# A change to a kernel

A Trainium2 kernel in raw Bass. Each change is traced through the code before it is run; then its result is given, and at the end why.

## The inputs

From the reference program:

~~~python
D_MODEL = 1024
BATCH = 1
SEQ = 256
DEPTH = 2
Q_BLOCK = 128
NEG_INF = -1e30
FORCE_SEL = 1e9
EPS = 1e-6
NSA_HEADS = 8
NSA_KV_GROUPS = 2
NSA_HPG = NSA_HEADS // NSA_KV_GROUPS
NSA_HEAD_DIM = 64
CMP_LEN = 32
CMP_STRIDE = 16
CMP_RATIO = CMP_LEN // CMP_STRIDE
CMP_HIDDEN = 128
SLC_BLOCK = 64
SLC_RATIO = SLC_BLOCK // CMP_STRIDE
SLC_TOPK = 16
SLC_LOCAL = 2
WINDOW = 512
MLA_HEADS = 8
MLA_Q_RANK = 256
MLA_KV_RANK = 128
MLA_NOPE_DIM = 64
MLA_ROPE_DIM = 32
MLA_QK_DIM = MLA_NOPE_DIM + MLA_ROPE_DIM
MLA_V_DIM = 64
ROPE_THETA = 10000.0
FOX_HEADS = 8
FOX_HEAD_DIM = 64
REL_BUCKETS = 32
REL_MAX_DIST = 128
N_BRANCHES = 3
N_GROUPS = 4
EXPERTS_PER_GROUP = 8
N_EXPERTS = N_GROUPS * EXPERTS_PER_GROUP
TOP_K_IN_GROUP = 2
EXPERT_DIM = 256
MOE_CHUNK = 128
NSA_Q_W = NSA_HEADS * NSA_HEAD_DIM
NSA_KV_W = 3 * 2 * NSA_KV_GROUPS * NSA_HEAD_DIM
NSA_G_W = 3 * NSA_HEADS
FOX_QKV_W = 3 * FOX_HEADS * FOX_HEAD_DIM
MERGE_W = N_BRANCHES * D_MODEL
D_IN = sum(IN_SPLITS)
~~~

The reference program's inputs, by name, type and shape:

~~~text
x: float32 [1, 256, 1024]
positions: int32 [1, 256]
rel_bias: float32 [32, 8]
norm_attn: float32 [2, 1024]
w_in: float32 [2, 1024, 6336]
b_merge: float32 [2, 3072]
cmp_pe: float32 [2, 32, 64]
cmp_k_w1: float32 [2, 2048, 128]
cmp_k_b1: float32 [2, 128]
cmp_k_w2: float32 [2, 128, 64]
cmp_v_w1: float32 [2, 2048, 128]
cmp_v_b1: float32 [2, 128]
cmp_v_w2: float32 [2, 128, 64]
mla_q_norm: float32 [2, 256]
mla_kv_norm: float32 [2, 128]
mla_w_uq: float32 [2, 256, 768]
mla_w_uk: float32 [2, 128, 512]
mla_w_uv: float32 [2, 128, 512]
fox_b_f: float32 [2, 8]
w_o_nsa: float32 [2, 512, 1024]
w_o_mla: float32 [2, 512, 1024]
w_o_fox: float32 [2, 512, 1024]
w_out: float32 [2, 1024, 1024]
norm_ffn: float32 [2, 1024]
moe_w_grp: float32 [2, 1024, 4]
moe_b_grp: float32 [2, 4]
moe_w_router: float32 [2, 1024, 32]
moe_b_router: float32 [2, 32]
moe_w_gate: float32 [2, 32, 1024, 256]
moe_w_up: float32 [2, 32, 1024, 256]
moe_w_down: float32 [2, 32, 256, 1024]
norm_final: float32 [1024]
~~~

## The kernel

This version passes the check below. Parts that the changes do not touch are left out, as marked.

~~~python
from contextlib import ExitStack
import numpy as np
import concourse.bass as bass
from concourse import mybir
from concourse.alu_op_type import AluOpType as ALU
F32 = mybir.dt.float32
I32 = mybir.dt.int32
U32 = mybir.dt.uint32
ACT = mybir.ActivationFunctionType
AX = mybir.AxisListType
ENG = mybir.EngineType
P = 128
D = 1024
T = 256
NT = T // P
DEPTH = 2
KD = D // P
EPS = 1e-6
BIG = 1e30
H = 8
DH = 64
NQ = H * DH
QK = 96
ROPE = 32
HALF = ROPE // 2
CMP = 16
NCMP = T // CMP - 1
HID = 128
NE = 32
NG = 4
F = 256
CAP = 32
NGRP = NE // 4
PASSES = T // CAP
SLOTS = 12
SLOT = 2048
ATT_LOADS = 36
LOADS = ATT_LOADS + 12 * NGRP
AHEAD = 5
TURNS = LOADS // SLOTS
assert LOADS % SLOTS == 0 and ATT_LOADS % SLOTS == 0
C_NQ, C_KC, C_KS, C_KW, C_G = 0, 512, 768, 1024, 1280
C_FQ, C_FK, C_FV, C_FF, C_MG = 1720, 2232, 2744, 3256, 3264
M_CQ, M_CKV, M_KR, M_FF, M_W = 24, 280, 408, 440, 448
L_MPA, L_MPB, L_NQ, L_KC, L_KS, L_KW, L_FQ, L_FK, L_FV, L_UQ, L_MRG, L_OUT = 0, 1, 2, 4, 5, 6, 7, 9, 11, 13, 14, 32
K_ID, K_TRI, K_ONES, K_STRICT, K_IOTA, K_HM, K_OK, K_MASK, K_INV, K_GRP, K_W = (
    0, 128, 256, 384, 512, 576, 584, 616, 872, 888, 920)
OH_W = 384
# ... lines 49 to 64 left out
    def onehot(dist, masked):
        n = np.maximum(dist, 0)
        ratio = np.log(np.maximum(n, 1).astype(np.float32) / np.float32(16)) / np.float32(np.log(8.0))
        large = 16 + (ratio.astype(np.float32) * np.float32(16)).astype(np.int32)
        b = np.where(n < 16, n, np.minimum(large, 31))
        o = np.zeros((33,) + dist.shape, np.float32)
        for i in range(32):
            o[i] = (b == i) & ~masked
        o[32] = masked
        return o
# ... lines 75 to 81 left out
class Chain:
    def __init__(self, eng, sem):
        self.eng, self.sem, self.n = eng, sem, 0
    def __call__(self, ins):
        ins.then_inc(self.sem, 1)
        self.n += 1
        return self.n
    def sync(self, n=None):
        self.eng.wait_ge(self.sem, self.n if n is None else n)
def bc(ap, shape):
    while len(ap.shape) < len(shape):
        ap = ap.unsqueeze(len(ap.shape))
    return ap.broadcast_to(list(shape))
def build(nc, A, out):
    with ExitStack() as ctx:
        program(nc, A, out, ctx)
def program(nc, A, out, ctx):
    def sb(name, shape, dt=F32):
        return ctx.enter_context(nc.sbuf_tensor(name, shape, dt))
    def sem(name):
        return ctx.enter_context(nc.semaphore(name))
    bank = [ctx.enter_context(nc.psum_tensor(f"bank{i}", [P, 512], F32)) for i in range(8)]
# ... lines 104 to 109 left out
    AW = 24448
    arena = sb("arena", [P, AW])
    ident = cst[:, K_ID:K_ID + P]
    table = nc.dram_tensor("bias_table", [H, P, OH_W], F32, kind="Internal").ap()
    def region(at, *dims):
        n = int(np.prod(dims))
        assert at + n <= AW, (at, n)
        v = arena[:, at:at + n]
        if len(dims) == 2:
            v = v.rearrange("p (a b) -> p a b", b=dims[1])
        if len(dims) == 3:
            v = v.rearrange("p (a b c) -> p a b c", b=dims[1], c=dims[2])
        if len(dims) == 4:
            v = v.rearrange("p (a b c d) -> p a b c d", b=dims[1], c=dims[2], d=dims[3])
        return v
    def tiny(at, *dims):
        n = int(np.prod(dims))
        v = small[:, at:at + n]
        assert at + n <= 700
        if len(dims) == 2:
            v = v.rearrange("p (a b) -> p a b", b=dims[1])
        if len(dims) == 3:
            v = v.rearrange("p (a b c) -> p a b c", b=dims[1], c=dims[2])
        return v
# ... lines 134 to 136 left out
    mixT = region(2048, KD, T)
# ... lines 138 to 159 left out
    uv = region(19840, NQ)
    oT = region(21376, 3, 4, T)
    cw1k = region(20352, 16, HID)
    kcp = region(23424, 2, 3, P)
# ... lines 164 to 170 left out
    mexp = region(15232, 4, T)
    mtmp = region(16768, 2, T)
    otmp = region(22400, 512)
    h2 = region(2048, NT, D)
# ... lines 175 to 177 left out
    XT = region(14848, 2, KD, P)
# ... lines 179 to 228 left out
    def csem(name):
        first[name] = sem(name)
        return first[name]
    s_small = csem("small_loaded")
    s_cw1 = csem("compress_w_loaded")
# ... lines 234 to 267 left out
    s_ln = csem("forget_softplus")
    s_gz = csem("gelu_exp_wanted")
    s_gexp = csem("gelu_exp")
    s_sx = csem("cmp_exp_wanted")
    s_sexp = csem("cmp_exp")
    s_pz = csem("pe_block_zeroed")
    s_lf = csem("log_forget_ready")
    s_fb = csem("cum_forget_psum")
    s_fbe = csem("cum_forget_read")
    s_hc = csem("hidden_psum")
    s_hid = csem("hidden_ready")
    s_kv = csem("compressed_psum")
    s_kcT = csem("compressed_ready")
    s_sc = csem("cmp_scores_psum")
    s_pc = csem("cmp_probs_ready")
    s_pct = csem("cmp_probsT_psum")
    s_pcT = csem("cmp_probsT_ready")
    s_oc = csem("cmp_out_psum")
    s_oce = csem("cmp_out_read")
    s_qk = csem("scores_psum")
    s_max = csem("scores_shifted")
    s_exp = csem("probs_ready")
    s_pt = csem("probsT_psum")
    s_ptd = csem("probsT_by_vector")
    s_pta = csem("probsT_by_scalar")
    s_pv = csem("values_summed")
    s_oe = csem("branch_out_read")
    s_ot = csem("outT_psum")
    s_oTe = csem("outT_read_by_vector")
    s_oTa = csem("outT_read_by_scalar")
    s_mg = csem("merge_psum")
    s_mge = csem("merge_exp")
    s_mgd = csem("merge_read")
    s_op = csem("out_projected")
    s_ope = csem("out_added")
    s_wr = csem("router_w_loaded")
    s_lg = csem("logits_psum")
    s_rx = csem("router_exp_wanted")
    s_rxe = csem("router_exp")
    s_sel = csem("selected")
    s_rk = csem("ranks_psum")
    s_S = csem("selection_ready")
    s_sw = csem("weighted_selection")
    s_st = csem("selectionT_psum")
    s_std = csem("selectionT_read_by_vector")
    s_sta = csem("selectionT_read_by_scalar")
    s_yz = csem("zeros_ready")
    s_xg = csem("gathered_psum")
    s_xge = csem("gathered_read")
    s_gu = csem("gate_up_psum")
    s_ge = csem("gate_exp")
    s_hd = csem("expert_hidden")
    s_hdt = csem("expert_hiddenT_psum")
    s_hde = csem("expert_hiddenT_ready")
    s_y = csem("expert_out_psum")
    s_ye = csem("expert_out_read")
    s_dc2 = csem("vector_loop_steps")
    s_scat = csem("group_scattered")
    s_acc = csem("experts_summed")
    s_acd = csem("sum_read_by_vector")
    s_aca = csem("sum_read_by_scalar")
# ... lines 329 to 337 left out
    ALL = [ENG.DVE, ENG.Activation, ENG.PE, ENG.Pool, ENG.SP]
    def w_in_cols(layer, c0, n):
        return A["w_in"][layer].rearrange("(p k) c -> p k c", k=KD)[:, :, c0:c0 + n]
    def slot_cols(n, w):
        return ring[:, n % SLOTS, 0:KD * w].rearrange("p (k c) -> p k c", k=KD)
    def attention_load(sp, layer, n):
        done = landed[n % SLOTS]
        def whole(src, w=256):
            sp.dma_start(slot_cols(n, w), src).then_inc(done, 16)
        if n == L_MPA:
            whole(w_in_cols(layer, C_G, 256))
        elif n == L_MPB:
            sp.dma_start(slot_cols(n, 192)[:, :, 0:184], w_in_cols(layer, C_G + 256, 184)).then_inc(done, 16)
            sp.dma_start(slot_cols(n, 192)[:, :, 184:192], w_in_cols(layer, C_FF, 8)).then_inc(s_mpb, 16)
        elif n in (L_NQ, L_NQ + 1):
            whole(w_in_cols(layer, C_NQ + 256 * (n - L_NQ), 256))
        elif n in (L_KC, L_KS, L_KW):
            whole(w_in_cols(layer, {L_KC: C_KC, L_KS: C_KS, L_KW: C_KW}[n], 256))
        elif n < L_UQ:
            b = {0: C_FQ, 1: C_FK, 2: C_FV}[(n - L_FQ) // 2]
            whole(w_in_cols(layer, b + 256 * ((n - L_FQ) % 2), 256))
        elif n == L_UQ:
            sp.dma_start(ring[:, n % SLOTS, 0:1536],
                         A["mla_w_uq"][layer].rearrange("(p j) c -> p (j c)", j=2)).then_inc(done, 16)
            sp.dma_start(ring[:, n % SLOTS, 1536:2048], A["mla_w_uk"][layer]).then_inc(s_uk, 16)
        elif n < L_OUT:
            half, i = divmod(n - L_MRG, 9)
            if 3 <= i < 6:
                w = A[("w_o_nsa", "w_o_mla", "w_o_fox")[i - 3]][layer].rearrange("(c p) n -> p c n", c=4)
                sp.dma_start(ring[:, n % SLOTS, :].rearrange("p (c n) -> p c n", c=4),
                             w[:, :, 512 * half:512 * half + 512]).then_inc(done, 16)
            else:
                q, b = i // 6, i % 3
                whole(w_in_cols(layer, C_MG + b * D + 512 * half + 256 * q, 256))
        else:
            i = n - L_OUT
            whole(A["w_out"][layer].rearrange("(k p) n -> p k n", k=KD)[:, :, 256 * i:256 * i + 256])
    def expert_load(sp, layer, e, i, slot, done):
        if i < 2:
            src = A["moe_w_gate" if i == 0 else "moe_w_up"][layer, e].rearrange("(p k) f -> p (k f)", k=KD)
        else:
            src = A["moe_w_down"][layer, e].rearrange("(p j) n -> p (j n)", j=2)
        sp.dma_start(slot, src).then_inc(done, 16)
    GROUP = [(e, m) for e in range(4) for m in (0, 1)] + [(e, 2) for e in range(4)]
# ... lines 382 to 392 left out
    with nc.Block() as block:
        @block.sync
        def _(sp):
            sp.dma_start(x[:, :, :], A["x"][0].rearrange("(t p) d -> p t d", p=P)).then_inc(u_ld, 16)
            sp.dma_start(cst[:, :], A["shape_c"]).then_inc(u_ld, 16)
            for n in range(AHEAD):
                attention_load(sp, 0, n)
        @block.gpsimd
        def _(pool):
            pool.memset(small[32:33, 0:H], -BIG).then_inc(u_ms, 1)
            pool.wait_ge(u_ms, 1)
            pool.memset(rexp, -0.5)
        @block.tensor
        def _(pe):
            pe.wait_ge(u_ld, 96)
            pe.wait_ge(u_ms, 1)
            pe.matmul(bank[0][0:H, 0:OH_W], rbe, ohs[:, 0:OH_W], start=True, stop=True).then_inc(u_pe, 1)
            for t in range(NT):
                for n in range(16):
                    c = OH_W + (t * 16 + n) * P
                    last = pe.matmul(bank[1][:, (t * 16 + n) * H:(t * 16 + n + 1) * H], ohs[:, c:c + P], rbe,
                                     start=True, stop=True)
            last.then_inc(u_pe, 1)
        @block.scalar
        def _(act):
            act.dma_start(small[0:32, 0:H], A["rel_bias"]).then_inc(u_ld, 16)
            for t in range(NT):
                act.dma_start(pos_i[:, t:t + 1], A["positions"][0, t * P:(t + 1) * P].rearrange("(p o) -> p o", o=1))\
                   .then_inc(u_ld, 16)
            act.dma_start(ohs, A["shape_oh"]).then_inc(u_ld, 16)
            act.wait_ge(u_cp, 1)
            act.dma_start(table, tabs.unsqueeze(1).broadcast_to([H, P, OH_W])).then_inc(u_tb, 16)
            act.wait_ge(u_sn, 1)
            act.activation(trig[:, :, :, :], ang[:, 4:6, :].rearrange("p a (t i) -> p a t i", t=NT), ACT.Sin)
        @block.vector
        def _(dve):
# ... lines 429 to 438 left out
            MAGIC = float(1.5 * 2 ** 23)
            TWO_PI = 2 * np.pi
            HI, MID = 6.28125, 0.0019340515136718750
            LO = float(TWO_PI - HI - MID)
# ... lines 443 to 467 left out
    def norm_scalar(act):
        for t in range(NT):
            act.activation(hA[:, t, :], x[:, t, :], ACT.Square, accum_out=ss[:, t:t + 1]).then_inc(s_ss, 1)
    def picked(t):
        return Ssel[:, t, 0:NGRP, :].rearrange("p i (e c) -> p (i e) c", e=4)
    def norm_pool(pool, g, use):
        pool.wait_ge(s_ss, NT * (use + 1))
        g(pool.tensor_scalar(ss[:, 2:4], ss[:, 0:2], 1.0 / D, EPS, ALU.mult, ALU.add))
        g.sync()
        pool.tensor_tensor(rstd[:, 0:2], ss[:, 2:4], rexp[:, 0:2], ALU.pow).then_inc(s_rstd, 1)
    def norm_vector(dve, use):
        dve.wait_ge(s_rstd, use + 1)
        for t in range(NT):
            dve.tensor_scalar(hA[:, t, :], x[:, t, :], rstd[:, t:t + 1], None, ALU.mult).then_inc(s_h, 1)
    def norm_tensor(pe, use):
        pe.wait_ge(s_h, NT * (use + 1))
        for r in range(4):
            for j in range(2):
                for t in range(NT):
                    last = pe.transpose(bank[r][:, j * T + t * P:j * T + t * P + P],
                                        hA[:, t, 2 * r + j::KD], ident)
            last.then_inc(s_ht, 1)
    def norm_ready(pe, k, use):
        pe.wait_ge(s_hTa if (k // 2) % 2 else s_hTd, 2 * use + k // 4 + 1)
    def norm_read_vector(dve, gain, use):
        for r in (0, 2):
            dve.wait_ge(s_ht, 4 * use + r + 1)
            dve.tensor_tensor(hT[:, 2 * r:2 * r + 2, :], bank[r][:, :].rearrange("p (j t) -> p j t", j=2),
                              bc(gain[:, 2 * r:2 * r + 2], [P, 2, T]), ALU.mult).then_inc(s_hTd, 1)
    def norm_read_scalar(act, gain, use):
        for r in (1, 3):
            act.wait_ge(s_ht, 4 * use + r + 1)
            for j in range(2):
                last = act.activation(hT[:, 2 * r + j, :], bank[r][:, j * T:(j + 1) * T], ACT.Copy,
                                      scale=gain[:, 2 * r + j:2 * r + j + 1])
            last.then_inc(s_hTa, 1)
    JOBS = L_UQ
    UNITS = 16
    FOX, MLA, SLC, WIN = range(4)
    def jobs_read(pe, n):
        pe.wait_ge(s_eva if n % 2 else s_evd, n // 2 + 1)
    def score_cols(u, t, half):
        return (u // 2) * 8 + t * 4 + (u % 2) * 2 + half
    def seg(t):
        return (0, P) if t == 0 else (P, P + T)
    with nc.Fori(0, DEPTH) as layer:
        def ring_wait(eng, n):
            eng.wait_ge(landed[n % SLOTS], (layer * TURNS + (n // SLOTS + 1)) * 16)
        with nc.Block() as block:
            @block.sync
            def _(sp):
# ... lines 519 to 521 left out
                for n in range(SLOTS, ATT_LOADS + SLOTS):
# ... lines 523 to 528 left out
                    elif m < L_OUT:
                        half, i = divmod(m - L_MRG, 9)
                        sp.wait_ge(s_mg, 12 * half + (4 if i < 3 else 10) + i % 3)
                    else:
                        sp.wait_ge(s_op, m - L_OUT + 1)
# ... lines 534 to 539 left out
                    if m == L_UQ:
                        sp.wait_ge(u_tb, 16)
                        sp.wait_ge(s_max, 4)
                        sp.dma_start(bias8, bass.AP(table.tensor, P - 1, [[OH_W - 1, P], [P * OH_W, H], [1, T]]))\
                          .then_inc(s_bias, 16)
# ... lines 545 to 560 left out
            def _(pe):
# ... lines 562 to 564 left out
                pe.transpose(bank[4][:, 32:48], stage_pe[0:16, :], ident[0:16, 0:16]).then_inc(s_prep, 1)
                def columns(dst, weight):
                    for k in range(KD):
                        last = pe.matmul(dst, weight(k), hT[:, k, :], start=(k == 0), stop=(k == KD - 1))
                    return last
                def rows(dst, t, weight):
                    for k in range(KD):
                        last = pe.matmul(dst, hT[:, k, t * P:(t + 1) * P], weight(k),
                                         start=(k == 0), stop=(k == KD - 1))
                    return last
                for n in range(JOBS):
                    ring_wait(pe, n)
                    if n == L_MPB:
                        pe.wait_ge(s_mpb, (layer + 1) * 16)
# ... lines 579 to 591 left out
                    for a in range(2):
                        if n in (L_NQ, L_NQ + 1, L_KC) or L_FQ <= n < L_FV:
                            last = columns(b[:, a, :], lambda k: w[:, k, a * P:(a + 1) * P])
                        elif n in (L_KS, L_KW):
                            if a == 0:
                                last = columns(b[:, 0, :], lambda k: w[:, k, 0:P])
                            else:
                                for t in range(NT):
                                    last = rows(b[:, 1, t * P:(t + 1) * P], t, lambda k: w[:, k, P:2 * P])
                        else:
                            wide = 192 if n == L_MPB else 256
                            last = rows(b[:, a, 0:wide], a, lambda k: w[:, k, 0:wide])
                    last.then_inc(s_proj, 1)
                pe.wait_ge(s_cw1, 32)
                pe.wait_ge(s_evd, L_KC // 2 + 1)
                for kv, w in enumerate((cw1k, cw1v)):
                    dst = bank[4][:, 64 * kv:64 * kv + 45].rearrange("p (g n) -> p g n", g=3)
                    for m in range(16):
# ... lines 610 to 625 left out
                pe.matmul(bank[7][:, 64:128], hvr, w2v, start=True, stop=True).then_inc(s_kv, 1)
                ring_wait(pe, L_UQ)
                pe.wait_ge(s_uk, (layer + 1) * 16)
                pe.wait_ge(s_latT, 2)
# ... lines 630 to 632 left out
                for i in range(4):
                    t, hf = divmod(i, 2)
                    for j in range(2):
                        last = pe.matmul(bank[i][:, 0:384], cqT[:, j, t * P:(t + 1) * P],
# ... lines 637 to 691 left out
                def operands(u):
                    br, c = divmod(u, 4)
                    for half in range(2):
                        r = slice(DH * half, DH * half + DH)
                        h = 2 * c + half
                        if br == FOX:
                            yield half, fqT[r, c, :], fkT[r, c, :], [fv[:, t, DH * h:DH * h + DH] for t in range(NT)]
                        elif br == MLA:
                            yield half, mqT[0:QK, h, :], mkT[0:QK, h, :], [mv[:, t, DH * h:DH * h + DH] for t in range(NT)]
                        else:
                            g = slice(DH * (c // 2), DH * (c // 2) + DH)
                            yield half, nqT[r, c, :], nkT[br - SLC][r, c // 2, :], [nv[:, t, br - SLC, g] for t in range(NT)]
                def scores(u):
                    if u >= 2:
                        pe.wait_ge(s_max, u - 1)
                    for t in range(NT):
                        for half, q, k, _v in operands(u):
                            lo, hi = seg(t)
                            last = pe.matmul(bank[2 * (u % 2) + half][:, lo:hi], q[:, t * P:(t + 1) * P],
                                             k[:, 0:hi - lo], start=True, stop=True)
                    last.then_inc(s_qk, 1)
                def turn(u):
                    pe.wait_ge(s_exp, u + 1)
                    if u:
                        pe.wait_ge(s_ptd, u)
                        pe.wait_ge(s_pta, u)
                    for half in range(2):
                        for i in range(3):
                            last = pe.transpose(bank[4 + half][:, i * P:(i + 1) * P],
                                                prob[:, u % 2, half, i * P:(i + 1) * P], ident)
                        last.then_inc(s_pt, 1)
                def values(u):
                    pe.wait_ge(s_ptd, u + 1)
                    pe.wait_ge(s_pta, u + 1)
                    g = u // 2
                    if u % 2 == 0 and g >= 2:
                        pe.wait_ge(s_oe, g - 1)
                    o = bank[6 + g % 2][:, :].rearrange("p (t i d) -> p t i d", t=NT, i=4)
                    for half, _q, _k, v in operands(u):
                        i = (u % 2) * 2 + half
                        pt = probT[:, u % 2, half, :]
                        pe.matmul(o[:, 0, i, :], pt[:, 0:P], v[0], start=True, stop=True)
                        pe.matmul(o[:, 1, i, :], pt[:, P:2 * P], v[0], start=True, stop=False)
                        last = pe.matmul(o[:, 1, i, :], pt[:, 2 * P:3 * P], v[1], start=False, stop=True)
                    last.then_inc(s_pv, 1)
                pe.wait_ge(s_mqte, 4)
                pe.wait_ge(s_fbe, 4)
                pe.wait_ge(s_oce, 2)
                scores(0)
                scores(1)
                for u in range(UNITS):
                    if u + 2 < UNITS:
                        scores(u + 2)
                    turn(u)
                    if u >= 1:
                        values(u - 1)
                values(UNITS - 1)
                pe.wait_ge(s_oe, 8)
                for i in range(6):
                    src = (on_, om_, of_)[i // 2]
                    for a in range(2):
                        c = 2 * (i % 2) + a
                        for t in range(NT):
                            last = pe.transpose(bank[i][:, (a * NT + t) * P:(a * NT + t + 1) * P],
                                                src[:, t, c * P:(c + 1) * P], ident)
                    last.then_inc(s_ot, 1)
                pe.wait_ge(s_oTe, 3)
                pe.wait_ge(s_oTa, 3)
                for q in range(24):
                    m, b = divmod(q, 3)
                    half = m // 4
                    lo, lm = L_MRG + 9 * half + 3 + b, L_MRG + 9 * half + 6 * ((m // 2) % 2) + b
                    if m % 4 == 0:
                        ring_wait(pe, lo)
                    if m % 2 == 0:
                        ring_wait(pe, lm)
                    if q >= 4:
                        pe.wait_ge(s_mgd, q - 3)
                    wm = slot_cols(lm, 256)
                    wo = ring[:, lo % SLOTS, :].rearrange("p (c n) -> p c n", c=4)
                    columns(bank[q % 4][:, 0:T], lambda k: wm[:, k, (m % 2) * P:(m % 2 + 1) * P])
                    for c in range(4):
                        last = pe.matmul(bank[q % 4][:, T:2 * T], wo[:, c, (m % 4) * P:(m % 4 + 1) * P],
                                         oT[:, b, c, :], start=(c == 0), stop=(c == 3))
                    last.then_inc(s_mg, 1)
                pe.wait_ge(s_mgd, 24)
                for i in range(4):
                    ring_wait(pe, L_OUT + i)
                    w = slot_cols(L_OUT + i, 256)
                    for t in range(NT):
                        for k in range(KD):
                            last = pe.matmul(bank[4 + i][:, t * T:(t + 1) * T], mixT[:, k, t * P:(t + 1) * P],
                                             w[:, k, :], start=(k == 0), stop=(k == KD - 1))
                    last.then_inc(s_op, 1)
            @block.scalar
            def _(act):
                s = Chain(act, s_ach)
                norm_scalar(act)
                small_loads = [
                    (g_att, A["norm_attn"][layer].rearrange("(p k) -> p k", k=KD)),
                    (g_ffn, A["norm_ffn"][layer].rearrange("(p k) -> p k", k=KD)),
                    (g_q, A["mla_q_norm"][layer].rearrange("(p k) -> p k", k=2)),
                    (g_kv, A["mla_kv_norm"][layer].rearrange("(p k) -> p k", k=1)),
                    (b1[:, 0:1], A["cmp_k_b1"][layer].rearrange("(p k) -> p k", k=1)),
                    (b1[:, 1:2], A["cmp_v_b1"][layer].rearrange("(p k) -> p k", k=1)),
                    (bf, A["fox_b_f"][layer].partition_broadcast(P)),
                    (stage_b[0:24, :], A["b_merge"][layer].rearrange("(c p) -> c p", p=P)),
                    (stage_pe[0:16, :], A["cmp_pe"][layer].rearrange("(m a) d -> m (a d)", a=2)),
                ]
                for dst, src in small_loads:
                    act.dma_start(dst, src).then_inc(s_small, 16)
                act.dma_start(cw1k, A["cmp_k_w1"][layer].rearrange("(m p) h -> p m h", p=P), max_dma_last_dim=512).then_inc(s_cw1, 16)
                act.dma_start(cw1v, A["cmp_v_w1"][layer].rearrange("(m p) h -> p m h", p=P), max_dma_last_dim=512).then_inc(s_cw1, 16)
# ... lines 805 to 810 left out
                def read(n, dst, src):
                    act.wait_ge(s_proj, n + 1)
                    act.activation(dst, src, ACT.Copy).then_inc(s_eva, 1)
                two = lambda b: b[:, :].rearrange("p (a c) -> p a c", a=2)
                read(1, mp[:, :, 256:448], two(bank[1])[:, :, 0:192])
                act.wait_ge(s_evd, 1)
                act.wait_ge(s_eva, 1)
                for t in range(NT):
                    act.activation(of_[:, t, 0:256], mp[:, t, M_CQ:M_CKV], ACT.Square,
                                   accum_out=ss[:, 4 + t:5 + t]).then_inc(s_lss, 1)
                    act.activation(of_[:, t, 256:384], mp[:, t, M_CKV:M_KR], ACT.Square,
                                   accum_out=ss[:, 6 + t:7 + t]).then_inc(s_lss, 1)
                read(3, nqT[:, 2:4, :], two(bank[3]))
                act.activation(ng, mp[:, :, 0:24], ACT.Exp, scale=-1.0).then_inc(s_gx, 1)
                act.wait_ge(s_z, 1)
# ... lines 826 to 829 left out
                for g in range(2):
                    for half in range(2):
                        act.activation(nkT[0][DH * half:DH * half + DH, g, :], bank[1][DH * g:DH * g + DH, 0:T], ACT.Copy)
                act.activation(nv[:, :, 0, :], two(bank[1])[:, 1, :].rearrange("p (t d) -> p t d", t=NT), ACT.Copy)\
                   .then_inc(s_eva, 1)
                read(7, fqT[:, 0:2, :], two(bank[3]))
                read(9, fkT[:, 0:2, :], two(bank[1]))
                read(11, fv[:, :, 0:256], two(bank[3]))
                act.wait_ge(s_gz, 1)
                act.activation(cmpt[:, 2, :], cmpt[:, 1, :], ACT.Exp, scale=-2 * 0.7978845608028654)\
# ... lines 840 to 843 left out
                act.activation(mkT[DH:QK, :, :], bank[6][0:ROPE, T:2 * T].unsqueeze(1).broadcast_to([ROPE, H, T]),
                               ACT.Copy).then_inc(s_kr, 1)
                for i in range(4):
                    act.wait_ge(s_mk, i + 1)
                    act.activation(mkT[0:DH, 2 * i:2 * i + 2, :],
                                   bank[5 + i % 2][0:DH, :].rearrange("p (a t) -> p a t", a=2), ACT.Copy)\
                       .then_inc(s_mke, 1)
                for t in range(NT):
                    act.wait_ge(s_mv, t + 1)
                    act.activation(mv[:, t, :], bank[(4, 7)[t]][:, :], ACT.Copy).then_inc(s_mve, 1)
                act.wait_ge(s_sx, 1)
                act.activation(pc, pc, ACT.Exp, scale=0.125).then_inc(s_sexp, 1)
                for i in range(4):
                    act.wait_ge(s_mqt, i + 1)
                    act.activation(mqT[0:QK, 2 * i:2 * i + 2, :],
                                   bank[i][0:QK, :].rearrange("p (a t) -> p a t", a=2), ACT.Copy)\
                       .then_inc(s_mqte, 1)
                for u in range(UNITS + 1):
                    if u < UNITS:
                        scale = QK ** -0.5 if u // 4 == MLA else DH ** -0.5
                        act.wait_ge(s_max, u + 1)
                        for half in range(2):
                            for t in range(NT):
                                lo, hi = seg(t)
                                c = score_cols(u, t, half)
                                pr = prob[:, u % 2, half, lo:hi]
                                last = act.activation(pr, pr, ACT.Exp, scale=scale, bias=mx[:, c:c + 1],
                                                      accum_out=sm[:, c:c + 1])
                        last.then_inc(s_exp, 1)
                    if u >= 1:
                        act.wait_ge(s_pt, 2 * u)
                        if u >= 3:
                            act.wait_ge(s_pv, u - 2)
                        act.activation(probT[:, (u - 1) % 2, 1, :], bank[5][:, 0:384], ACT.Copy)\
                           .then_inc(s_pta, 1)
                for i in (1, 3, 5):
                    act.wait_ge(s_ot, i + 1)
                    act.activation(oT[:, i // 2, 2:4, :], two(bank[i]), ACT.Copy).then_inc(s_oTa, 1)
                for q in range(24):
                    m, b = divmod(q, 3)
                    act.wait_ge(s_mg, q + 1)
                    if q >= 4:
                        act.wait_ge(s_mgd, q - 3)
                    act.activation(mexp[:, q % 4, :], bank[q % 4][:, 0:T], ACT.Exp, scale=-1.0,
                                   bias=nbm[:, b * KD + m:b * KD + m + 1]).then_inc(s_mge, 1)
            @block.vector
            def _(dve):
                s = Chain(dve, s_dch)
                two = lambda b: b[:, :].rearrange("p (a c) -> p a c", a=2)
                norm_vector(dve, 0)
                dve.wait_ge(s_small, 9 * 16)
                norm_read_vector(dve, g_att, 0)
                dve.wait_ge(s_prep, 1)
                dve.wait_ge(s_pz, 1)
                dve.tensor_scalar(nbm, bank[4][:, 0:24], -1.0, None, ALU.mult)
                for kv in range(2):
                    last = dve.tensor_copy(kcp[:, kv, 2, 0:16], bank[4][:, 32:48])
                s(last)
                def read(n, dst, src):
                    dve.wait_ge(s_proj, n + 1)
                    dve.tensor_copy(dst, src).then_inc(s_evd, 1)
                read(0, mp[:, :, 0:256], two(bank[0]))
                read(2, nqT[:, 0:2, :], two(bank[2]))
                dve.wait_ge(s_eva, 1)
                z = lft[:, 0, :].rearrange("p (t h) -> p t h", t=NT)
                s(dve.tensor_tensor(z, mp[:, :, M_FF:M_W], bf.unsqueeze(1).broadcast_to([P, NT, H]), ALU.add))
                s.sync()
                s(dve.tensor_scalar(lft[:, 2, :], lft[:, 0, :], -1.0, None, ALU.mult))
                s.sync()
                dve.tensor_tensor(lft[:, 1, :], lft[:, 0, :], lft[:, 2, :], ALU.max).then_inc(s_z, 1)
                dve.wait_ge(s_lrstd, 2)
# ... lines 915 to 919 left out
                prod = [krt[:, i, :].rearrange("p (t c) -> p t c", t=NT) for i in range(4)]
                for i, (a, b) in enumerate(((k1, cos), (k2, sin), (k1, sin), (k2, cos))):
                    s(dve.tensor_tensor(prod[i], a, b, ALU.mult))
                s.sync()
# ... lines 924 to 926 left out
                for par in range(2):
                    for g in range(2):
                        last = dve.tensor_copy(kcp[DH * par:DH * par + DH, :, g, :],
                                               two(bank[L_KC % 4])[DH * g:DH * g + DH, :, par::2])
                last.then_inc(s_evd, 1)
                dve.wait_ge(s_gx, 1)
# ... lines 933 to 941 left out
                for g in range(2):
                    for half in range(2):
                        dve.tensor_copy(nkT[1][DH * half:DH * half + DH, g, :], bank[2][DH * g:DH * g + DH, 0:T])
                dve.tensor_copy(nv[:, :, 1, :], two(bank[2])[:, 1, :].rearrange("p (t d) -> p t d", t=NT))\
                   .then_inc(s_evd, 1)
                read(8, fqT[:, 2:4, :], two(bank[0]))
                read(10, fkT[:, 2:4, :], two(bank[2]))
                read(12, fv[:, :, 256:512], two(bank[0]))
                Z, Q, E = cmpt[:, 0, :], cmpt[:, 1, :], cmpt[:, 2, :]
                Zb = Z.rearrange("p (v g n) -> p v g n", v=2, g=2)
# ... lines 952 to 967 left out
                dve.wait_ge(s_latp, 1)
                dve.tensor_tensor(cqT, two(bank[5]), bc(g_q, [P, 2, T]), ALU.mult).then_inc(s_latT, 1)
                dve.tensor_scalar(ckvT, bank[6][:, 0:T], g_kv, None, ALU.mult).then_inc(s_latT, 1)
                dve.wait_ge(s_gexp, 1)
# ... lines 972 to 985 left out
                for i in range(4):
                    t, hf = divmod(i, 2)
                    dve.wait_ge(s_mq, i + 1)
                    s(dve.tensor_copy(qtm[:, t, 384 * hf:384 * hf + 384], bank[i][:, 0:384]))
                s.sync()
                qv = qtm.rearrange("p t (h d) -> p t h d", h=H)
                prod = [qrt[:, i, :].rearrange("p (t h c) -> p t h c", t=NT, h=H) for i in range(4)]
                for i, (lo, tr) in enumerate(((DH, 0), (DH + HALF, 1), (DH, 1), (DH + HALF, 0))):
                    for t in range(NT):
                        s(dve.tensor_tensor(prod[i][:, t], qv[:, t, :, lo:lo + HALF],
                                            trig[:, tr, t, :].unsqueeze(1).broadcast_to([P, H, HALF]), ALU.mult))
                s.sync()
# ... lines 998 to 1031 left out
                for i in range(4):
                    dve.wait_ge(s_fb, i + 1)
                    b = two(bank[(4, 7)[i % 2]])
                    mask = cst[:, K_MASK:K_MASK + T].unsqueeze(1).broadcast_to([P, 2, T])
                    dve.scalar_tensor_tensor(out=bias8[:, 2 * i:2 * i + 2, :], in0=b, scalar=-8.0, in1=mask,
# ... lines 1037 to 1046 left out
                def shifted(u):
                    br, c = divmod(u, 4)
                    dve.wait_ge(s_qk, u + 1)
                    if u == 0:
# ... lines 1051 to 1055 left out
                    for half in range(2):
                        h = 2 * c + half
                        for t in range(NT):
                            lo, hi = seg(t)
                            if br == MLA:
                                b = cst[:, K_MASK + P * (1 - t):K_MASK + T]
                            elif t == 1:
                                b = bias8[:, h, :]
                            else:
                                b = bias0[:, h, :] if br == FOX else bias8[:, h, P:T]
                            col = score_cols(u, t, half)
                            last = dve.tensor_tensor_reduce(
                                out=prob[:, u % 2, half, lo:hi], in0=bank[2 * (u % 2) + half][:, lo:hi], in1=b,
                                scale=1.0, scalar=-3e38, op0=ALU.add, op1=ALU.max, accum_out=mx[:, col:col + 1])
                            s(last)
                    s.sync()
                    m = mx[:, 8 * (u // 2):8 * (u // 2) + 8].rearrange("p (t v s) -> p t v s", t=NT, s=2)[:, :, u % 2, :]
                    scale = QK ** -0.5 if br == MLA else DH ** -0.5
                    dve.tensor_scalar(m, m, -scale, None, ALU.mult).then_inc(s_max, 1)
                def read_out(g):
                    br, gg = divmod(g, 2)
                    dve.wait_ge(s_pv, 2 * g + 2)
                    r = coef[:, 8 * g:8 * g + 8]
                    s(dve.reciprocal(r, sm[:, 8 * g:8 * g + 8]))
                    s.sync()
                    if br >= SLC:
                        for t in range(NT):
                            rt = r[:, 4 * t:4 * t + 4].rearrange("p (c s) -> p c s", s=2)
                            s(dve.tensor_tensor(rt, rt, gates[:, t, 2 * gg:2 * gg + 2, :, br - SLC + 1], ALU.mult))
                        s.sync()
                    o = bank[6 + g % 2][:, :].rearrange("p (a d) -> p a d", d=DH)
                    acc = (of_, om_, on_, on_)[br][:, :, 256 * gg:256 * gg + 256]
                    if br < SLC:
                        dst = acc.rearrange("p t (i d) -> p t i d", d=DH)
                        for t in range(NT):
                            last = dve.tensor_tensor(dst[:, t], o[:, 4 * t:4 * t + 4, :],
                                                     bc(r[:, 4 * t:4 * t + 4], [P, 4, DH]), ALU.mult)
                        last.then_inc(s_oe, 1)
                    else:
                        s(dve.tensor_tensor(otmp.rearrange("p (a d) -> p a d", d=DH), o, bc(r, [P, 8, DH]), ALU.mult))
                        s.sync()
                        dve.tensor_tensor(acc, acc, otmp.rearrange("p (t c) -> p t c", t=NT), ALU.add)\
                           .then_inc(s_oe, 1)
                        dve.wait_ge(s_oe, g + 1)
                for u in range(UNITS + 2):
                    if u < UNITS:
                        shifted(u)
                    if 1 <= u <= UNITS:
                        dve.wait_ge(s_pt, 2 * u - 1)
                        if u >= 3:
                            dve.wait_ge(s_pv, u - 2)
                        dve.tensor_copy(probT[:, (u - 1) % 2, 0, :], bank[4][:, 0:384]).then_inc(s_ptd, 1)
                    if u >= 3 and u % 2 == 1:
                        read_out((u - 3) // 2)
                for i in (0, 2, 4):
                    dve.wait_ge(s_ot, i + 1)
                    dve.tensor_copy(oT[:, i // 2, 0:2, :], two(bank[i])).then_inc(s_oTe, 1)
                for q in range(24):
                    m, b = divmod(q, 3)
                    e = mexp[:, q % 4, :]
                    dve.wait_ge(s_mge, q + 1)
                    s(dve.tensor_scalar(e, e, 1.0, None, ALU.add))
                    s.sync()
                    s(dve.reciprocal(e, e))
                    s.sync()
                    if b == 0:
                        dve.tensor_tensor(mixT[:, m, :], e, bank[q % 4][:, T:2 * T], ALU.mult).then_inc(s_mgd, 1)
                    else:
                        s(dve.tensor_tensor(mtmp[:, q % 2, :], e, bank[q % 4][:, T:2 * T], ALU.mult))
                        s.sync()
                        dve.wait_ge(s_mgd, q)
                        dve.tensor_tensor(mixT[:, m, :], mixT[:, m, :], mtmp[:, q % 2, :], ALU.add).then_inc(s_mgd, 1)
                for i in range(4):
                    dve.wait_ge(s_op, i + 1)
                    xi = x[:, :, 256 * i:256 * i + 256]
                    dve.tensor_tensor(xi, xi, two(bank[4 + i]), ALU.add)
        with nc.Block() as block:
            def got(eng, j, slot):
                eng.wait_ge(landed[slot], (layer * TURNS + j + (ATT_LOADS // SLOTS + 1)) * 16)
            @block.sync
            def _(sp):
                sp.dma_start(wrt[:, :, 0:NG], A["moe_w_grp"][layer].rearrange("(p k) g -> p k g", k=KD)).then_inc(s_wr, 16)
                sp.dma_start(wrt[:, :, NG:], A["moe_w_router"][layer].rearrange("(p k) g -> p k g", k=KD)).then_inc(s_wr, 16)
                sp.dma_start(rb[:, 0:NG], A["moe_b_grp"][layer].partition_broadcast(P)).then_inc(s_wr, 16)
                sp.dma_start(rb[:, NG:], A["moe_b_router"][layer].partition_broadcast(P)).then_inc(s_wr, 16)
                with sp.Fori(0, NGRP - 1) as j:
                    for i, (e, m) in enumerate(GROUP):
                        if i == 0:
                            sp.wait_ge(s_gu, j + 1)
                        if i == 8:
                            sp.wait_ge(s_y, j * 2 + 2)
                        expert_load(sp, layer, j * 4 + (4 + e), m, ring[:, i, :], landed[i])
                with sp.If(layer < DEPTH - 1):
                    sp.wait_ge(s_gu, NGRP)
                    for n in range(AHEAD):
                        attention_load(sp, DEPTH - 1, n)
            @block.gpsimd
            def _(pool):
                g = Chain(pool, s_gc2)
                norm_pool(pool, g, 1)
                pool.wait_ge(s_rstd, 2)
                g(pool.memset(Ssel[:, :, NGRP, :], 0.0))
                g.sync()
                g(pool.memset(STw[:, 0, :], 0.0))
                g.sync()
                pool.memset(ysb, 0.0).then_inc(s_yz, 1)
                for t in range(NT):
                    pool.wait_ge(s_S, t + 1)
                    pool.tensor_tensor(Sw[:, t], picked(t), bc(Wsel[:, t, :], [P, NE, CAP]), ALU.mult).then_inc(s_sw, 1)
            @block.tensor
            def _(pe):
# ... lines 1167 to 1187 left out
                def gather(sel):
                    for half in range(2):
                        b = bank[7 - half]
                        for a in range(4):
                            for t in range(NT):
                                last = pe.matmul(b[:, a * P:(a + 1) * P], h2[:, t, 4 * half + a::KD], sel(t),
                                                 start=(t == 0), stop=(t == NT - 1))
                        last.then_inc(s_xg, 1)
                pe.wait_ge(s_S, 2)
                gather(lambda t: Ssel[:, t, 0, :])
                for i in range(4):
                    t, r = divmod(i, 2)
                    pe.wait_ge(s_sw, t + 1)
                    if i >= 2:
                        pe.wait_ge(s_std if i % 2 == 0 else s_sta, (i - 2) // 2 + 1)
                    for a in range(4):
                        last = pe.transpose(bank[4 + i % 2][:, a * P:(a + 1) * P],
# ... lines 1205 to 1209 left out
                def scatter(q, rhs):
                    for m in range(KD):
                        last = pe.matmul(bank[m // 2][:, (m % 2) * T:(m % 2 + 1) * T], ysb[:, q, m * P:(m + 1) * P], rhs,
                                         start=False, stop=False, skip_group_check=True)
                    return last
                with pe.Fori(0, NGRP // 2) as j:
                    for q in range(2):
# ... lines 1217 to 1227 left out
                        pe.wait_ge(s_ye, j * 4 + 2 * q)
                        gather(lambda t: Ssel[:, t, j * 2 + (q + 1), :])
                        pe.wait_ge(s_hd, j * 2 + (q + 1))
                        for a in range(2):
# ... lines 1232 to 1257 left out
            def _(act):
# ... lines 1259 to 1264 left out
                for i in (1, 3):
                    t, r = divmod(i, 2)
                    act.wait_ge(s_st, i + 1)
                    act.activation(STw[:, 1 + 4 * r:5 + 4 * r, t * P:(t + 1) * P],
                                   bank[5][:, :].rearrange("p (a c) -> p a c", a=4), ACT.Copy).then_inc(s_sta, 1)
                act.wait_ge(s_yz, 1)
                with act.Fori(0, NGRP // 2) as j:
# ... lines 1272 to 1365 left out
                def gathered(half, q):
                    dve.tensor_tensor(XT[:, q, 4 * half:4 * half + 4, :], bank[7 - half][:, :].rearrange("p (a c) -> p a c", a=4),
                                      bc(g_ffn[:, 4 * half:4 * half + 4], [P, 4, P]), ALU.mult).then_inc(s_xge, 1)
# ... lines 1369 to 1404 left out
        with nc.If(over > 0):
            (o_sel, o_xg, o_xge, o_gu, o_ge, o_hd, o_hdt, o_hde, o_y, o_ye, o_st, o_wt, o_wte, o_sum) = s_o
            over_sems = range(s_ow.num, s_o[-1].num + 1)
            XO = XT[:, 0, :, 0:CAP]
# ... lines 1409 to 1411 left out
                    def _(dve):
                        dve.tensor_scalar(Rk, Rk, -float(CAP), None, ALU.add)
# ... lines 1414 to 1416 left out
                        def _(sp):
                            for i in range(3):
                                expert_load(sp, layer, ex, i, ovw[:, i, :], s_ow)
# ... lines 1420 to 1452 left out
                        def _(act):
                            act.wait_ge(o_gu, 1)
                            act.activation(hid[0:CAP, 0, :], bank[1][0:CAP, 0:F], ACT.Exp, scale=-1.0).then_inc(o_ge, 1)
                            for n in range(2):
                                act.wait_ge(o_y, n + 1)
                                act.activation(ysb[0:CAP, 0, 512 * n:512 * n + 512], bank[3 + n][0:CAP, :], ACT.Copy)\
                                   .then_inc(o_ye, 1)
# ... lines 1460 to 1504 left out
        def _(sp):
            sp.dma_start(gfin, A["norm_final"].partition_broadcast(P)).then_inc(f_ld, 16)
            for t in range(NT):
                sp.wait_ge(f_o, t + 1)
                sp.dma_start(out[0, t * P:(t + 1) * P, :], hA[:, t, :]).then_inc(stored, 16)
            sp.wait_ge(stored, 16 * NT)
        @block.scalar
        def _(act):
            for t in range(NT):
                act.activation(hA[:, t, :], x[:, t, :], ACT.Square, accum_out=ss[:, t:t + 1]).then_inc(f_ss, 1)
        @block.gpsimd
        def _(pool):
            g = Chain(pool, f_st)
            pool.wait_ge(f_ss, NT)
            g(pool.tensor_scalar(ss[:, 2:4], ss[:, 0:2], 1.0 / D, EPS, ALU.mult, ALU.add))
            g.sync()
            pool.tensor_tensor(rstd[:, 0:2], ss[:, 2:4], rexp[:, 0:2], ALU.pow).then_inc(f_rs, 1)
        @block.vector
        def _(dve):
            dve.wait_ge(f_rs, 1)
            dve.wait_ge(f_ld, 16)
            for t in range(NT):
                dve.scalar_tensor_tensor(out=hA[:, t, :], in0=x[:, t, :], scalar=rstd[:, t:t + 1], in1=gfin,
                                         op0=ALU.mult, op1=ALU.mult).then_inc(f_o, 1)
_INS = ["x", "positions", "rel_bias", "norm_attn", "w_in", "b_merge", "cmp_pe", "cmp_k_w1", "cmp_k_b1", "cmp_k_w2",
# ... lines 1530 to 1532 left out
def kernel(**inputs):
# ... lines 1534 to 1538 left out
    for name, a in [(n, inputs[n]) for n in _INS] + [("shape_c", consts[0]), ("shape_oh", consts[1])]:
        a = np.ascontiguousarray(a)
        arrays[f"in_{name}"] = a
        aps[name] = nc.dram_tensor(f"in_{name}", a.shape, mybir.dt.from_np(a.dtype), kind="ExternalInput").ap()
    out = nc.dram_tensor("out_0", (1, T, D), F32, kind="ExternalOutput").ap()
# ... lines 1544 to 1547 left out
~~~

## The check

Each version is built for the chip and then run in the instruction-level simulator with its race detector on. The run must end, and the outputs must be finite and agree with the reference within bounds. A version can fail by a data race, a semaphore race, a deadlock, NaN or inf, wrong values, a read of memory that it has not written, or a refusal by the build. The simulator fills memory that was never written with NaN and refuses most reads of bytes that still belong to an earlier tile.

## Change 1, to the kernel above

~~~diff
--- before.py
+++ after.py
@@ -295,6 +295,7 @@
     s_ot = csem("outT_psum")
     s_oTe = csem("outT_read_by_vector")
     s_oTa = csem("outT_read_by_scalar")
+    s_mgl = csem("merge_logits_psum")
     s_mg = csem("merge_psum")
     s_mge = csem("merge_exp")
     s_mgd = csem("merge_read")
@@ -737,39 +738,64 @@
                 pe.wait_ge(s_mqte, 4)
                 pe.wait_ge(s_fbe, 4)
                 pe.wait_ge(s_oce, 2)
+                def merge_loads(q):
+                    m, b = divmod(q, 3)
+                    return L_MRG + 9 * (m // 4) + 3 + b, L_MRG + 9 * (m // 4) + 6 * ((m // 2) % 2) + b
+                def gate_logits(q):
+                    m, lm = q // 3, merge_loads(q)[1]
+                    if m % 2 == 0:
+                        ring_wait(pe, lm)
+                    wm = slot_cols(lm, 256)
+                    columns(bank[q % 4][:, 0:T], lambda k: wm[:, k, (m % 2) * P:(m % 2 + 1) * P]).then_inc(s_mgl, 1)
                 scores(0)
                 scores(1)
                 for u in range(UNITS):
                     if u + 2 < UNITS:
                         scores(u + 2)
+                    if u == UNITS - 2:
+                        pe.wait_ge(s_max, UNITS - 1)
+                        gate_logits(0)
                     turn(u)
                     if u >= 1:
                         values(u - 1)
+                    if u == UNITS - 2:
+                        gate_logits(1)
+                pe.wait_ge(s_max, UNITS)
+                gate_logits(2)
                 values(UNITS - 1)
-                pe.wait_ge(s_oe, 8)
-                for i in range(6):
+                gate_logits(3)
+                for n, i in enumerate((2, 3, 4, 5, 0, 1)):
                     src = (on_, om_, of_)[i // 2]
+                    if n == 0:
+                        pe.wait_ge(s_ptd, UNITS)
+                    elif n == 1:
+                        pe.wait_ge(s_pta, UNITS)
+                    elif n == 2:
+                        pe.wait_ge(s_oe, 7)
+                    elif n == 3:
+                        pe.wait_ge(s_oTe, 1)
+                    elif n == 4:
+                        pe.wait_ge(s_oTa, 1)
+                        pe.wait_ge(s_oe, 8)
+                    else:
+                        pe.wait_ge(s_oTe, 2)
                     for a in range(2):
                         c = 2 * (i % 2) + a
                         for t in range(NT):
-                            last = pe.transpose(bank[i][:, (a * NT + t) * P:(a * NT + t + 1) * P],
+                            last = pe.transpose(bank[4 + n % 3][:, (a * NT + t) * P:(a * NT + t + 1) * P],
                                                 src[:, t, c * P:(c + 1) * P], ident)
                     last.then_inc(s_ot, 1)
                 pe.wait_ge(s_oTe, 3)
                 pe.wait_ge(s_oTa, 3)
                 for q in range(24):
                     m, b = divmod(q, 3)
-                    half = m // 4
-                    lo, lm = L_MRG + 9 * half + 3 + b, L_MRG + 9 * half + 6 * ((m // 2) % 2) + b
+                    lo = merge_loads(q)[0]
                     if m % 4 == 0:
                         ring_wait(pe, lo)
-                    if m % 2 == 0:
-                        ring_wait(pe, lm)
                     if q >= 4:
                         pe.wait_ge(s_mgd, q - 3)
-                    wm = slot_cols(lm, 256)
+                        gate_logits(q)
                     wo = ring[:, lo % SLOTS, :].rearrange("p (c n) -> p c n", c=4)
-                    columns(bank[q % 4][:, 0:T], lambda k: wm[:, k, (m % 2) * P:(m % 2 + 1) * P])
                     for c in range(4):
                         last = pe.matmul(bank[q % 4][:, T:2 * T], wo[:, c, (m % 4) * P:(m % 4 + 1) * P],
                                          oT[:, b, c, :], start=(c == 0), stop=(c == 3))
@@ -876,12 +902,12 @@
                             act.wait_ge(s_pv, u - 2)
                         act.activation(probT[:, (u - 1) % 2, 1, :], bank[5][:, 0:384], ACT.Copy)\
                            .then_inc(s_pta, 1)
-                for i in (1, 3, 5):
-                    act.wait_ge(s_ot, i + 1)
-                    act.activation(oT[:, i // 2, 2:4, :], two(bank[i]), ACT.Copy).then_inc(s_oTa, 1)
+                for n, i in ((1, 3), (3, 5), (5, 1)):
+                    act.wait_ge(s_ot, n + 1)
+                    act.activation(oT[:, i // 2, 2:4, :], two(bank[4 + n % 3]), ACT.Copy).then_inc(s_oTa, 1)
                 for q in range(24):
                     m, b = divmod(q, 3)
-                    act.wait_ge(s_mg, q + 1)
+                    act.wait_ge(s_mgl, q + 1)
                     if q >= 4:
                         act.wait_ge(s_mgd, q - 3)
                     act.activation(mexp[:, q % 4, :], bank[q % 4][:, 0:T], ACT.Exp, scale=-1.0,
@@ -1107,9 +1133,9 @@
                         dve.tensor_copy(probT[:, (u - 1) % 2, 0, :], bank[4][:, 0:384]).then_inc(s_ptd, 1)
                     if u >= 3 and u % 2 == 1:
                         read_out((u - 3) // 2)
-                for i in (0, 2, 4):
-                    dve.wait_ge(s_ot, i + 1)
-                    dve.tensor_copy(oT[:, i // 2, 0:2, :], two(bank[i])).then_inc(s_oTe, 1)
+                for n, i in ((0, 2), (2, 4), (4, 0)):
+                    dve.wait_ge(s_ot, n + 1)
+                    dve.tensor_copy(oT[:, i // 2, 0:2, :], two(bank[4 + n % 3])).then_inc(s_oTe, 1)
                 for q in range(24):
                     m, b = divmod(q, 3)
                     e = mexp[:, q % 4, :]
@@ -1118,6 +1144,7 @@
                     s.sync()
                     s(dve.reciprocal(e, e))
                     s.sync()
+                    dve.wait_ge(s_mg, q + 1)
                     if b == 0:
                         dve.tensor_tensor(mixT[:, m, :], e, bank[q % 4][:, T:2 * T], ALU.mult).then_inc(s_mgd, 1)
                     else:
~~~

### Trace

**Step 1. The hunks.**
- H1 adds the semaphore `s_mgl`.
- H2 (PE) splits off `gate_logits(q)`, which writes `bank[q % 4][:, 0:T]` and increments `s_mgl`. Calls q = 0..3 move into the attention tail. The six output transposes now run in order i = 2,3,4,5,0,1 into `bank[4 + n % 3]` with new waits, and `pe.wait_ge(s_oe, 8)` moves to n = 4.
- H3 (ScalarE): the `oT` copies read banks 5, 4, 6 for n = 1, 3, 5. The merge Exp waits on `s_mgl` in place of `s_mg`.
- H4 (VectorE): the `oT` copies read banks 4, 6, 5 for n = 0, 2, 4.
- H5 (VectorE) adds `dve.wait_ge(s_mg, q + 1)` before the read of `bank[q % 4][:, T:2 * T]`.

**Step 2. Early `gate_logits`: are banks 0 to 3 free of score readers?**
`scores(u)` writes banks `2 * (u % 2) + half`, so unit 14 uses banks 0 and 1 and unit 15 uses banks 2 and 3. `shifted(u)` reads them, runs `s.sync()`, then increments `s_max`, which reaches u + 1.
- `gate_logits(0)` and `(1)` follow `pe.wait_ge(s_max, UNITS - 1)`, value 15: `shifted(14)` is complete.
- `gate_logits(2)` and `(3)` follow `pe.wait_ge(s_max, UNITS)`, value 16: `shifted(15)` is complete.

The attention Exp works on `prob` in SBUF and touches no bank. These two waits free the four banks.

**Step 3. Early `ring_wait`: can it block?**
For q = 0,1,2, m = 0 and lm = 14, 15, 16, slots 2, 3, 4, second turn. For q = 3, m = 1 and lm = 14 again, with no wait needed. The printed SyncE branch waits on `s_mg` only for m in the merge range, to release a slot for the load twelve later. Loads 14 to 16 reuse the slots of jobs 2 to 4, which are projection jobs. The printed SyncE waits in that neighbourhood are `sp.wait_ge(u_tb, 16)` and `sp.wait_ge(s_max, 4)`, both met long before u = 14. The rest of that loop is left out and is not judged. The printed lines show no cycle.

Slot release: `s_mg` at 4 + b follows q = 3 + b, whose `gate_logits` precede it among the PE's matmuls. The Trainium skill, "PSUM — Partial Sum Buffer", states that matmuls start and complete in program order, so the weight reads are over by then.

**Step 4. Transposes into banks 4 to 6.**

| n | i | source | bank | earlier reader of bank | wait |
|---|---|---|---|---|---|
| 0 | 2 | `om_` | 4 | `probT` copy by VectorE | `s_ptd` 16 |
| 1 | 3 | `om_` | 5 | `probT` copy by ScalarE | `s_pta` 16 |
| 2 | 4 | `of_` | 6 | `read_out(6)` | `s_oe` 7 |
| 3 | 5 | `of_` | 4 | VectorE copy n = 0 | `s_oTe` 1 |
| 4 | 0 | `on_` | 5 | ScalarE copy n = 1 | `s_oTa` 1 |
| 5 | 1 | `on_` | 6 | VectorE copy n = 2 | `s_oTe` 2 |

Each overwrite has its wait. Are the sources ready? `of_` is written by `read_out(0)` and `(1)`, `om_` by `(2)` and `(3)`, `on_` by `(4)` to `(7)`. `values(14)` has g = 7 and waits `s_oe >= 6`, which covers `om_` and `of_`. `on_` is covered by `pe.wait_ge(s_oe, 8)` at n = 4. During n = 2 and 3, `read_out(7)` reads bank 7 only.

**Step 5. Copies into `oT`.**
Destinations: VectorE writes `oT[:, 1, 0:2]`, `oT[:, 2, 0:2]`, `oT[:, 0, 0:2]`, and ScalarE writes the matching `2:4` halves, so branch and column mapping agree with `src = (on_, om_, of_)[i // 2]`.

`otmp = region(22400, 512)` lies inside `oT = region(21376, 3, 4, T)`. Branch 1 starts at 21376 + 1024 = 22400, so `otmp` covers `oT[:, 1, 0:2]`. Does the n = 0 copy overwrite `otmp` while `read_out(7)` still uses it? Both run on VectorE, and `read_out(7)` ends with `dve.wait_ge(s_oe, g + 1)`, value 8, before the copy is issued. ScalarE's n = 1 copy covers 22912 to 23424, just past `otmp`. No overlap remains open.

Deadlock test: PE n = 3 needs the VectorE copy n = 0, which follows `read_out(7)`, which needs `s_pv >= 16`. That was incremented by `values(15)` before the transposes. The chain resolves.

**Step 6. The write of `mexp`.**
`mexp = region(15232, 4, T)` is now written once `s_mgl >= 1`, but ScalarE reaches that loop only after `act.wait_ge(s_ot, 6)`, which follows `s_oe >= 8`. Attention buffers sharing those bytes are therefore finished. Slot reuse is still guarded by `act.wait_ge(s_mgd, q - 3)`.

**Step 7. The merge Exp against the output matmuls in one bank.**
Before the change the Exp waited `s_mg >= q + 1`, incremented after both halves of `bank[q % 4]` were written. It now waits `act.wait_ge(s_mgl, q + 1)` and reads `bank[q % 4][:, 0:T]`, all 128 partitions. The PE writes `bank[q % 4][:, T:2 * T]`, all 128 partitions, with four matmuls. Is anything ordering the two?

- q = 0: `s_mgl` is already 4. ScalarE finishes copy n = 5, increments `s_oTa` to 3 and goes straight to the Exp on bank 0. The PE is released by `pe.wait_ge(s_oTa, 3)`, passes `ring_wait(pe, 17)` and writes bank 0, columns 256 to 511. Both start from the same event.
- q = 4: the PE waits `s_mgd >= 1`, runs `gate_logits(4)` into bank 0, `s_mgl` becomes 5, and the output matmuls follow at once. ScalarE wakes on `s_mgl >= 5` with `s_mgd >= 1` already met, and reads bank 0 during them.
- q = 12: `s_mgd >= 9`, `s_mgl` 13, bank 0, the same pattern.
- q = 23: `s_mgd >= 20`, `s_mgl` 24, bank 3, again unordered.

The PE never waits on `s_mge`, and ScalarE no longer waits on `s_mg`. The route through `s_mgd` covers trip q − 4 only. The Trainium skill, "PSUM — Partial Sum Buffer", warns that a TensorE write and a ScalarE read on one bank and quadrant collide even at disjoint columns, and that guarding must be by bank and quadrant rather than by address. This is an unordered pair on one PSUM bank on every trip.

**Step 8. Remaining places.**
Values: the output group opens with `start=(c == 0)`, which clears written-bits over the bank but leaves data, and the logit group is already closed. The logits in columns 0 to 255 stay readable.

H5 orders VectorE's read of columns 256 to 511 after the matmuls, and `dve.wait_ge(s_mge, q + 1)` orders it after the Exp on that bank.

`s_mgl`: increments come from the PE alone, 24 per layer, matching the last wait of 24. It is made through `csem`, which records it in `first`; the lines that clear semaphores between layers are left out and are not judged. All new operands are fp32 PSUM outputs of 256 or 128 columns within one bank, legal for the PE.

**Step 9. Weighing.**
Steps 2 to 6 close on printed waits, and no deadlock or wrong mapping appears. The one fault found is step 7: the ScalarE read of `bank[q % 4][:, 0:T]` and the PE write of `bank[q % 4][:, T:2 * T]` have no semaphore between them on any schedule, first at q = 0 of layer 0. The bytes are disjoint, so a check by address alone would let the version through with right values, which leaves some chance of a pass. The forecast is a data race in the form of a PSUM bank conflict.

Verdict before the run: it fails with a data race (chance of passing: 17 in 100).

### Result

The version failed with a data race.

~~~text
PsumBankConflict: PSUM bank conflict (core 0): PE WRITE(bank0) and the earlier Activation READ(bank0) both use PSUM bank 0, partitions 0-31, and nothing orders them: the earlier instruction is Activation instruction #141 and engine PE is only synchronized with Activation instructions through #140.
Prior Instruction I-1889 : ACT Activation wait:S[merge_logits_psum]>=1 out=[dt.float32@arena_set+15232:[[24448, 128], [1, 256]]] in=[dt.float32@bank0_set:[[512, 128], [1, 256]], dt.float32@small_set+22:[[700, 128], [1, 1]], -1, 0] func=ActivationFunctionType.Exp  update:S[merge_exp]++1
Current Instruction I-1276 :  PE Matmult wait:S[landed5]>=R[PE_tmp_691] out=[dt.float32@bank0_set+256:[[512, 128], [1, 256]]] in=[dt.float32@arena_set+21376:[[24448, 128], [1, 256]], dt.float32@ring_set+10240:[[24576, 128], [1, 128]]] start_tensor_calc=True stop_tensor_calc=False tile_size=(128, 128) tile_position=(0, 0) 
~~~

## Trying a fix

Step 7 found it: Activation I-1889 waits only for `merge_logits_psum` and reads bank 0, columns 0 to 255; PE I-1276, `landed5`, writes the same bank at +256. The PE needs `s_mge >= q + 1` before each output group; `gate_logits` can stay early.

~~~diff
--- before.py
+++ after.py
@@ -797,4 +797,5 @@
                         gate_logits(q)
                     wo = ring[:, lo % SLOTS, :].rearrange("p (c n) -> p c n", c=4)
+                    pe.wait_ge(s_mge, q + 1)
                     for c in range(4):
                         last = pe.matmul(bank[q % 4][:, T:2 * T], wo[:, c, (m % 4) * P:(m % 4 + 1) * P],
~~~

Exp q now completes before the output matmuls of trip q, and Exp q + 4 still waits for the logits that follow `s_mgd >= q + 1`. No cycle forms: Exp q needs `s_mgl >= q + 1` and `s_mgd >= q - 3`, neither dependent on output q. The new wait adds no increment. The remaining risk is a hidden fault in the later trips, in layer 1 or in the left-out semaphore clearing for `s_mgl`; a pass is likely. Chance of passing: 89 in 100.

The patched version passed the check.

The run confirms that `pe.wait_ge(s_mge, q + 1)` lets every trip pass the check in the simulator; the patched version was not run on a chip. The patch cures the fault and keeps all early `gate_logits` calls. It gives up the overlap of Exp q with the output matmuls of the same trip. Output sums in banks 4 to 7, with VectorE's two reads moved along, could keep it.

## Why change 1 failed

The deciding rule is in the message and in the Trainium skill, "PSUM — Partial Sum Buffer": two engines that access one bank and quadrant at the same time collide even at disjoint columns. Before the change `act.wait_ge(s_mg, q + 1)` held the Exp behind both matmul groups of `bank[q % 4]`. By that page, a run on a chip in which the two overlap would end with an error status and likely wrong reads; no chip run was made.

The trace in hindsight. Step 7 decided it, and the message confirms its pair at q = 0. Steps 2, 4, 5 and 6, on the freed banks, the `oT` copies and `mexp`, hold in the patched version's run.

Step 3 left the unprinted part of the SyncE load loop unjudged, and step 8 the unprinted clearing of `s_mgl`. The patched version keeps those lines and the early `gate_logits`, so both doubts are settled for the simulator. Step 9's doubt about a check by address alone is settled too: the message objects by bank and partitions. The trace named no second fault, and none showed.

To carry over. When a wait is moved to an earlier semaphore so that a reader of one part of a PSUM bank overlaps further matmuls, check which bank those matmuls write. Disjoint columns of the same bank and quadrant still need a semaphore between the engines, or separate banks.
